# A change to a kernel

A Trainium2 kernel in raw Bass. Each change is traced through the code before it is run; then its result is given, and at the end why.

## The inputs

From the reference program:

~~~python
D_MODEL = 1024
BATCH = 1
SEQ = 2048
DEPTH = 1
N_META = 16
MLA_HEADS = 4
QK_NOPE_DIM = 128
QK_ROPE_DIM = 64
QK_HEAD_DIM = QK_NOPE_DIM + QK_ROPE_DIM
V_HEAD_DIM = 128
Q_LORA_RANK = 256
KV_LORA_RANK = 256
ROPE_THETA = 10000.0
Q_BLOCK = 128
DN_HEADS = 4
DN_HEAD_DIM = 128
DN_WIDTH = DN_HEADS * DN_HEAD_DIM
DN_CONV_WIDTH = 4
DN_CHUNK = 64
MIX_WIDTH = MLA_HEADS * V_HEAD_DIM + DN_WIDTH
IN_COLS = Q_LORA_RANK + KV_LORA_RANK + QK_ROPE_DIM + 3 * DN_WIDTH + DN_WIDTH + 2 * DN_HEADS
D_FF = 2816
FFN_CONV_WIDTH = 3
NORM_EPS = 1e-6
kernel_name = "hymba_mla_gdn_convglu_layer"
_drawn_inputs = setup_inputs
def setup_inputs(seed: int = 0) -> dict:
    key = jax.random.key(seed)
    ks = jax.random.split(key, 26)
    f32 = jnp.float32
    nrm = lambda k, shape, scale: jax.random.normal(k, shape, f32) * scale
    gain = lambda k, shape: 1.0 + 0.02 * jax.random.normal(k, shape, f32)
    Ld = DEPTH
    dt = jnp.exp(jax.random.uniform(ks[14], (Ld, DN_HEADS), f32, math.log(1e-3), math.log(1e-1)))
    return {
        "x": nrm(ks[0], (BATCH, SEQ, D_MODEL), 1.0),
        "meta_tokens": nrm(ks[1], (N_META, D_MODEL), 1.0),
        "attn_norm_w": gain(ks[2], (Ld, D_MODEL)),
        "w_in": nrm(ks[3], (Ld, D_MODEL, IN_COLS), D_MODEL ** -0.5),
        "q_a_norm_w": gain(ks[4], (Ld, Q_LORA_RANK)),
        "w_q_b": nrm(ks[5], (Ld, Q_LORA_RANK, MLA_HEADS * QK_HEAD_DIM), Q_LORA_RANK ** -0.5),
        "kv_a_norm_w": gain(ks[6], (Ld, KV_LORA_RANK)),
        "w_kv_b": nrm(ks[7], (Ld, KV_LORA_RANK, MLA_HEADS * (QK_NOPE_DIM + V_HEAD_DIM)), KV_LORA_RANK ** -0.5),
        "q_norm_w": gain(ks[8], (Ld, QK_HEAD_DIM)),
        "k_norm_w": gain(ks[9], (Ld, QK_HEAD_DIM)),
        "mla_out_norm_w": gain(ks[10], (Ld, V_HEAD_DIM)),
        "dn_conv_w": nrm(ks[11], (Ld, DN_CONV_WIDTH, 3 * DN_WIDTH), DN_CONV_WIDTH ** -0.5),
        "dn_A_log": jnp.log(jax.random.uniform(ks[12], (Ld, DN_HEADS), f32, 1.0, 16.0)),
        "dn_dt_bias": dt + jnp.log(-jnp.expm1(-dt)),
        "dn_out_norm_w": gain(ks[13], (Ld, DN_HEAD_DIM)),
        "w_out": nrm(ks[15], (Ld, MIX_WIDTH, D_MODEL), MIX_WIDTH ** -0.5),
        "ffn_norm_w": gain(ks[16], (Ld, D_MODEL)),
        "w_gate": nrm(ks[17], (Ld, D_MODEL, D_FF), D_MODEL ** -0.5),
        "w_up": nrm(ks[18], (Ld, D_MODEL, D_FF), D_MODEL ** -0.5),
        "ffn_conv_w": nrm(ks[19], (Ld, FFN_CONV_WIDTH, D_FF), FFN_CONV_WIDTH ** -0.5),
        "ffn_conv_b": nrm(ks[20], (Ld, D_FF), 0.01),
        "w_down": nrm(ks[21], (Ld, D_FF, D_MODEL), D_FF ** -0.5),
    }
def setup_inputs(seed=0):
    import zlib
    import numpy as np
    out = dict(_drawn_inputs(seed))
    spreads = {}
    factors = {'q_a_norm_w': 4.972,
     'kv_a_norm_w': 2.909,
     'q_norm_w': 4.541,
     'k_norm_w': 4.69,
     'mla_out_norm_w': 11.256,
     'dn_out_norm_w': 21.721,
     'ffn_norm_w': 4.694,
     'ffn_conv_b': 27.318}
    for name, (base, spread) in spreads.items():
        noise = np.random.default_rng([zlib.crc32(name.encode()), seed]).standard_normal(out[name].shape)
        drawn = base * np.exp(spread * noise) if base else spread * noise
        out[name] = __import__('jax').numpy.asarray(drawn.astype(out[name].dtype))
    for name, factor in factors.items():
        out[name] = (out[name] * factor).astype(out[name].dtype)
    return out
~~~

## The kernel

This version passes the check below. Parts that the changes do not touch are left out, as marked.

~~~python
from contextlib import ExitStack
import numpy as np
import concourse.bass as bass
from concourse import mybir
F32 = mybir.dt.float32
F32R = mybir.dt.float32r
ALU = mybir.AluOpType
ACT = mybir.ActivationFunctionType
AX = mybir.AxisListType
P = 128
SEQ = 2048
N_META = 16
L = N_META + SEQ
TILES = -(-L // P)
LP = TILES * P
D = 1024
KD = D // P
HEADS = 4
NOPE, ROPE, VD = 128, 64, 128
# ... lines 20 to 23 left out
CHUNK = 64
DN_PAD = (-N_META) % CHUNK
# ... lines 26 to 30 left out
TOKW = 2 * LORA + DNW + ROPE + 2 * HEADS
# ... lines 32 to 34 left out
def tiles(eng, n, front, mid, back=None):
    def at(t):
        return (t, t % 2, t // 2)
    def step(t, nxt, prev):
        if nxt is not None and front:
            front(*nxt)
        if mid:
            mid(*t)
        if prev is not None and back:
            back(*prev)
    if front:
        front(*at(0))
    step(at(0), at(1), None)
    turns = (n - 2) // 2
    with eng.Fori(0, turns) as p:
        even, odd, even2, odd2 = (2 * p, 0, p), (2 * p + 1, 1, p), (2 * p + 2, 0, p + 1), (2 * p + 3, 1, p + 1)
        step(odd, even2, even)
        step(even2, odd2, odd)
    for t in range(2 * turns + 1, n):
        step(at(t), at(t + 1) if t + 1 < n else None, at(t - 1))
    if back:
        back(*at(n - 1))
def steps(eng, n, *parts):
    first, last = min(o for o, _ in parts), max(o for o, _ in parts)
    start = 1 - first + (1 - first) % 2
    def single(t):
        for o, part in parts:
            if 0 <= t + o < n:
                part(t + o, (t + o) % 2, (t + o) // 2)
    for t in range(-last, start):
        single(t)
    turns = (n - 1 - last - start) // 2
    with eng.Fori(0, turns) as p:
        for i in range(2):
            for o, part in parts:
                t = start + i + o
                part(2 * p + t, t % 2, p + t // 2)
    for t in range(start + 2 * turns, n - first):
        single(t)
# ... lines 74 to 84 left out
def f(ap):
    return ap.bitcast(F32)
# ... lines 87 to 91 left out
def stage_project(nc, A, S):
    with ExitStack() as ctx:
        r = Room(nc, ctx, "pj")
        w_hi = r.sb("w_hi", [P, KD, TOKW], F32R)
        w_lo = r.sb("w_lo", [P, KD, TOKW], F32R)
        w_raw = [r.sb(f"w_raw{i}", [P, TOKW]) for i in range(2)]
# ... lines 98 to 102 left out
        u_hi = [r.sb(f"u_hi{i}", [P, KD, P], F32R) for i in range(2)]
        u_lo = [r.sb(f"u_lo{i}", [P, KD, P], F32R) for i in range(2)]
# ... lines 105 to 107 left out
        pT = r.ps("pT", [P, KD, P])
        pP = [r.ps(f"pP{i}", [P, 3, 512]) for i in range(2)]
        w_loaded, w_half, w_ready = r.sems("w_loaded"), r.sem("w_half"), r.sem("w_ready")
        consts, id_made, head_loaded = r.sem("consts"), r.sem("id_made"), r.sem("head_loaded")
        x_loaded, x_sum, x_root, x_inv = r.sems("x_loaded"), r.sems("x_sum"), r.sems("x_root"), r.sems("x_inv")
        xn_ready, turned, hi_ready, u_ready = r.sems("xn_ready"), r.sems("turned"), r.sems("hi_ready"), r.sem("u_ready")
        projected, tok_ready = r.sems("projected"), r.sems("tok_ready")
# ... lines 115 to 117 left out
        def _(sp):
            sp.dma_start(gain[:, :], A["attn_norm_w"][0:1, :].to_broadcast([P, D])).then_inc(consts, 16)
            def load(t, s, u):
                sp.wait_ge(xn_ready[s], u)
                if isinstance(t, int) and t == 0:
                    sp.dma_start(xt[0][0:N_META, :], A["meta_tokens"]).then_inc(head_loaded, 16)
                    sp.dma_start(xt[0][N_META:P, :], A["x"][0, 0:P - N_META, :]).then_inc(x_loaded[0], 16)
                elif isinstance(t, int) and t == TILES - 1:
                    sp.dma_start(xt[s][0:L % P, :], A["x"][0, SEQ - L % P:SEQ, :]).then_inc(x_loaded[s], 16)
                else:
                    sp.dma_start(xt[s][:, :], A["x"][0, bass.ds(t * P - N_META, P), :]).then_inc(x_loaded[s], 16)
            def weights():
                for k in range(KD):
                    if k >= 2:
                        sp.wait_ge(w_ready, k - 1)
                    rows = slice(k * P, k * P + P)
                    w = A["w_in"][0, rows, :]
                    for to, of, n in ((0, 0, 2 * LORA), (2 * LORA, C_Z, DNW), (2 * LORA + DNW, C_KPE, ROPE),
# ... lines 136 to 144 stand in the diff
        def _(pool):
            make_identity(pool, ident, id_made)
            def store(t, s, u):
                cols = bass.ds(t * P, P)
                pool.wait_ge(u_ready, t + 1)
                pool.dma_start(S["uT"][0, :, :, cols], f(u_hi[s][:, :, :])).then_inc(u_stored[s], 16)
                pool.dma_start(S["uT"][1, :, :, cols], f(u_lo[s][:, :, :])).then_inc(u_stored[s], 16)
                pool.wait_ge(tok_ready[s], u + 1)
                pool.dma_start(S["tok"][cols, :], tok[s][:, :]).then_inc(tok_stored[s], 16)
            tiles(pool, TILES, None, store)
            for s in range(2):
                pool.wait_ge(u_stored[s], 32 * ((TILES + 1 - s) // 2))
                pool.wait_ge(tok_stored[s], 16 * ((TILES + 1 - s) // 2))
        @block.scalar
        def _(act):
            def split(k):
                act.wait_ge(w_loaded[k % 2], 64 * (k // 2 + 1))
                act.activation(w_hi[:, k, :], w_raw[k % 2][:, :], ACT.Copy).then_inc(w_half, 1)
            def front(t, s, u):
                if isinstance(t, int) and t == 0:
                    act.wait_ge(head_loaded, 16)
                    act.wait_ge(consts, 17)
                act.wait_ge(x_loaded[s], 16 * (u + 1))
                act.activation(junk[:, :], xt[s][:, :], ACT.Square, accum_out=ss[s][:, 0:1]).then_inc(x_sum[s], 1)
# ... lines 169 to 181 stand in the diff
                act.activation(tok[s][:, 0:1024].rearrange("p (b n) -> p b n", b=2), pP[s][:, 0:2, :], ACT.Copy)
                act.activation(tok[s][:, 1024:TOKW], pP[s][:, 2, 0:TOKW - 1024], ACT.Copy).then_inc(tok_ready[s], 1)
            tiles(act, TILES, front, mid, back)
        @block.vector
        def _(dve):
            dve.memset(eps[:, :], EPS).then_inc(consts, 1)
            dve.wait_ge(consts, 17)
            def front(t, s, u):
                dve.wait_ge(x_root[s], u + 1)
                dve.reciprocal(ss[s][:, 2:3], ss[s][:, 1:2]).then_inc(x_inv[s], 1)
                dve.wait_ge(x_inv[s], u + 1)
# ... lines 193 to 207 stand in the diff
            pe.wait_ge(id_made, 2)
            def turn(t, s, u):
                pe.wait_ge(xn_ready[s], u + 1)
                pe.wait_ge(u_ready, t)
                for k in range(KD):
                    m = pe.transpose(pT[:, k, :], xn[s][:, k * P:k * P + P], ident[:, :])
                m.then_inc(turned[s], 1)
            def multiply(t, s, u):
                pe.wait_ge(u_ready, t + 1)
                pe.wait_ge(tok_ready[s], u)
                for k in range(KD):
                    if isinstance(t, int) and t == 0:
                        pe.wait_ge(w_ready, k + 1)
                    for n_pass, (a, b) in enumerate(((u_hi, w_hi), (u_hi, w_lo), (u_lo, w_hi))):
                        for bank, lo, n in ((0, 0, 512), (1, 512, 512), (2, 1024, TOKW - 1024)):
                            m = pe.matmul(pP[s][:, bank, 0:n], a[s][:, k, :], b[:, k, lo:lo + n],
                                          start=(k == 0 and n_pass == 0), stop=(k == KD - 1 and n_pass == 2))
                m.then_inc(projected[s], 1)
            tiles(pe, TILES, None, turn, multiply)
def stage_qkv(nc, A, S):
    with ExitStack() as ctx:
        r = Room(nc, ctx, "qkv")
        QW, KVW = HEADS * QK, HEADS * (NOPE + VD)
        w_raw = r.sb("w_raw", [P, 2, QW + KVW])
        w_hi = r.sb("w_hi", [P, 2, QW + KVW], F32R)
        w_lo = r.sb("w_lo", [P, 2, QW + KVW], F32R)
        ident = r.sb("ident", [P, P])
# ... lines 235 to 266 left out
        consts, id_made, w_loaded = r.sem("consts"), r.sem("id_made"), r.sem("w_loaded")
        w_half, w_ready = r.sem("w_half"), r.sem("w_ready")
# ... lines 269 to 271 left out
        multiplied, q_out, kv_out = r.sems("multiplied"), r.sems("q_out"), r.sems("kv_out")
        squares, sums, sums_all, roots, inverses = r.sems("squares"), r.sems("sums"), r.sems("sums_all"), r.sems("roots"), r.sems("inverses")
        scaled, pool_step, q_rotated, k_turned, k_rotated = r.sems("scaled"), r.sem("pool_step"), r.sems("q_rotated"), r.sems("k_turned"), r.sems("k_rotated")
        turned, qx_ready, kx_ready, stored, v_stored = r.sems("turned"), r.sems("qx_ready"), r.sems("kx_ready"), r.sems("stored"), r.sems("v_stored")
        block = ctx.enter_context(nc.Block())
        @block.sync
        def _(sp):
            sp.dma_start(w_raw[:, :, 0:QW], A["w_q_b"][0].rearrange("(k p) n -> p k n", p=P)).then_inc(w_loaded, 16)
            sp.dma_start(w_raw[:, :, QW:], A["w_kv_b"][0].rearrange("(k p) n -> p k n", p=P)).then_inc(w_loaded, 16)
# ... lines 281 to 286 left out
            def load(t, s, u):
                rows = bass.ds(t * P, P)
                sp.wait_ge(latn_ready[s], u)
                sp.wait_ge(w_loaded, 32)
                sp.dma_start(lat[s][:, :], S["tok"][rows, 0:2 * LORA]).then_inc(loaded[s], 16)
                sp.dma_start(kpe[s][:, :], S["tok"][rows, 2 * LORA + DNW:2 * LORA + DNW + ROPE]).then_inc(loaded[s], 16)
            def load_tables(t, s, u):
                sp.wait_ge(k_rotated[s], u)
                sp.wait_ge(w_loaded, 32)
                sp.dma_start(trig[s][:, :, :], A["rope"][bass.ds(t * P, P), :, :]).then_inc(trig_loaded[s], 16)
            def store(t, s, u):
# ... lines 298 to 300 left out
                sp.wait_ge(w_loaded, 32)
                for x, to in ((qx, S["qT"]), (kx, S["kT"])):
                    sp.dma_start(to[:, 0:NOPE, cols].rearrange("h d t -> d h t"), x[s][:, 0:4, :]).then_inc(stored[s], 16)
                    for odd in range(2):
                        rows = slice(odd * ROPE, odd * ROPE + ROPE)
                        heads = to.rearrange("(g o) d t -> o g d t", o=2)[odd]
                        sp.dma_start(heads[:, NOPE:QK, cols].rearrange("g d t -> d g t"),
                                     x[s][rows, 4:6, :]).then_inc(stored[s], 16)
                sp.dma_start(S["v"][:, :, bass.ds(t, 1), :].rearrange("h p j d -> p (h j) d"), kv[s][:, :, NOPE:]).then_inc(v_stored[s], 16)
            steps(sp, TILES, (2, load), (1, load_tables), (-1, store))
            for s in range(2):
                sp.wait_ge(stored[s], 96 * ((TILES + 1 - s) // 2))
                sp.wait_ge(v_stored[s], 16 * ((TILES + 1 - s) // 2))
        @block.gpsimd
        def _(pool):
# ... lines 316 to 318 left out
            def rotate(t, s, u):
# ... lines 320 to 336 left out
                pool.tensor_tensor(kturn[:, 0:HALF], kprod[:, 0, :], kprod[:, 1, :], ALU.subtract)
                pool.tensor_tensor(kturn[:, HALF:], kprod[:, 2, :], kprod[:, 3, :], ALU.add).then_inc(k_turned[s], 1)
                pool.wait_ge(turned[s], u)
                pool.tensor_tensor(qrope[s][:, :, 0:HALF], qprod[:, 0, :, :], qprod[:, 1, :, :], ALU.subtract)
# ... lines 341 to 346 left out
            tiles(pool, TILES, None, rotate)
        @block.scalar
        def _(act):
            act.wait_ge(w_loaded, 32)
            act.activation(w_hi[:, :, :], w_raw[:, :, :], ACT.Copy).then_inc(w_half, 1)
# ... lines 352 to 363 left out
            def latents_hi(t, s, u):
                act.wait_ge(lat_turned[s], u + 1)
                act.wait_ge(multiplied[s], u)
                act.activation(l_hi[s][:, :, :], pL[:, :, :], ACT.Copy).then_inc(l_hi_ready[s], 1)
            def heads(t, s, u):
                act.wait_ge(multiplied[s], u + 1)
                act.wait_ge(scaled[s], u)
                act.wait_ge(v_stored[s], 16 * u)
                act.activation(q[s][:, :, :].rearrange("p h d -> p (h d)"), pQ[:, 0:QW], ACT.Copy).then_inc(q_out[s], 1)
                act.activation(kv[s][:, :, :].rearrange("p h d -> p (h d)"), pKV[:, :], ACT.Copy).then_inc(kv_out[s], 1)
# ... lines 374 to 382 left out
            def out(t, s, u):
                act.wait_ge(turned[s], u + 1)
                act.wait_ge(stored[s], 96 * u)
                act.activation(qx[s][:, 0:4, :], pX[:, 0, :, :], ACT.Copy, scale=nope_gain[:, 0:1])
                act.activation(qx[s][:, 4:6, :], pX[:, 2, 0:2, :], ACT.Copy).then_inc(qx_ready[s], 1)
            steps(act, TILES, (1, latents), (0, heads), (1, latents_hi), (0, head_roots), (-1, out))
        @block.vector
        def _(dve):
            dve.memset(eps[:, :], EPS).then_inc(consts, 1)
            dve.wait_ge(w_half, 1)
            dve.tensor_tensor(w_lo[:, :, :], w_raw[:, :, :], f(w_hi[:, :, :]), ALU.subtract).then_inc(w_ready, 1)
# ... lines 394 to 405 left out
            def latents_lo(t, s, u):
                dve.wait_ge(l_hi_ready[s], u + 1)
                dve.tensor_tensor(l_lo[s][:, :, :], pL[:, :, :], f(l_hi[s][:, :, :]), ALU.subtract).then_inc(l_ready[s], 1)
# ... lines 409 to 415 left out
            def scale(t, s, u):
# ... lines 417 to 419 left out
                dve.wait_ge(turned[s], u)
# ... lines 421 to 430 left out
            steps(dve, TILES, (1, latents), (0, heads), (1, latents_lo), (0, scale), (-1, out))
        @block.tensor
        def _(pe):
# ... lines 434 to 440 left out
            def heads(t, s, u):
                if isinstance(t, int) and t == 0:
                    pe.wait_ge(w_ready, 1)
                pe.wait_ge(l_ready[s], u + 1)
                pe.wait_ge(kv_out[1 - s], u + s)
                for to, w0, n, k0 in ((pQ[:, 0:512], 0, 512, 0), (pQ[:, 512:QW], 512, QW - 512, 0),
                                      (pKV[:, 0:512], QW, 512, 2), (pKV[:, 512:1024], QW + 512, 512, 2)):
                    for k in range(2):
                        for n_pass, (a, b) in enumerate(((l_hi, w_hi), (l_hi, w_lo), (l_lo, w_hi))):
                            m = pe.matmul(to, a[s][:, k0 + k, :], b[:, k, w0:w0 + n],
                                          start=(k == 0 and n_pass == 0), stop=(k == 1 and n_pass == 2))
                m.then_inc(multiplied[s], 1)
            def out(t, s, u):
# ... lines 454 to 463 left out
                m.then_inc(turned[s], 1)
            steps(pe, TILES, (0, heads), (1, latents), (-1, out))
def stage_conv(nc, A, S):
    with ExitStack() as ctx:
# ... lines 468 to 473 left out
        REST = YW - FULL * P
        u_hi = r.sb("u_hi", [P, KD, L], F32R)
        u_lo = r.sb("u_lo", [P, KD, L], F32R)
        w_raw = [r.sb(f"w_raw{i}", [P, KD, P]) for i in range(2)]
        w_hi = [r.sb(f"w_hi{i}", [P, KD, P], F32R) for i in range(2)]
        w_lo = [r.sb(f"w_lo{i}", [P, KD, P], F32R) for i in range(2)]
# ... lines 480 to 486 left out
        pT = [r.ps(f"pT{i}", [P, 4, P]) for i in range(2)]
        consts, id_made, taps_turned, zeroed = r.sem("consts"), r.sem("id_made"), r.sem("taps_turned"), r.sem("zeroed")
        taps_ready, u_loaded = r.sem("taps_ready"), r.sems("u_loaded", NG)
        w_loaded, w_half, w_ready = r.sems("w_loaded"), r.sems("w_half"), r.sems("w_ready")
        product, raw_out, conv_step = r.sems("product"), r.sems("raw_out", NG), r.sem("conv_step")
        convolved, active, turned = r.sems("convolved"), r.sems("active"), r.sems("turned")
# ... lines 493 to 497 left out
        def _(sp):
            sp.dma_start(taps_in[:, :], A["dn_conv_w"][0].rearrange("j (m p) -> (j m) p", p=P)).then_inc(consts, 16)
            def load(t, s, u):
                sp.wait_ge(w_ready[s], u)
                sp.wait_ge(consts, 16)
                sp.dma_start(w_raw[s][:, :, :], A["w_in"][0].rearrange("(k p) n -> p k n", p=P)[
                    :, :, bass.ds(C_QKV + t * P, P)]).then_inc(w_loaded[s], 16)
                if isinstance(t, int) and t == 0:
                    for g in range(NG):
                        part = slice(g * CG * N, (g + 1) * CG * N)
                        for k in range(KD):
                            sp.dma_start(f(u_hi[:, k, part]), S["uT"][0, :, k, part]).then_inc(u_loaded[g], 16)
                            sp.dma_start(f(u_lo[:, k, part]), S["uT"][1, :, k, part]).then_inc(u_loaded[g], 16)
# ... lines 511 to 525 left out
        def _(act):
            def split(t, s, u):
                act.wait_ge(w_loaded[s], 16 * (u + 1))
                act.wait_ge(product[s], NG * u)
                act.activation(w_hi[s][:, :, :], w_raw[s][:, :, :], ACT.Copy).then_inc(w_half[s], 1)
            def out(t, s, u):
                for g in range(NG):
# ... lines 533 to 535 left out
                    act.activation(raw[:, o:o + CG * N].rearrange("p (c n) -> p c n", c=CG),
                                   pG[g][:, :, 0:N], ACT.Copy).then_inc(raw_out[g], 1)
# ... lines 538 to 540 left out
            def copy(t, s, u):
                act.wait_ge(stored, 32 * t)
                for q, blocks in QUADS[0::2]:
                    act.wait_ge(turned[s], len(QUADS) * u + q + 1)
                    if q == len(QUADS) - 1:
                        act.wait_ge(out_dve, DVE_QUADS * (t + 1))
                    act.activation(ob[:, int(blocks[0]):int(blocks[-1]) + 1, :], pT[q % 2][:, 0:len(blocks), :],
                                   ACT.Copy).then_inc(out_act, 1)
            steps(act, MT, (1, split), (-1, silu), (0, out), (-1, copy))
        @block.vector
        def _(dve):
            dve.wait_ge(taps_turned, 1)
            dve.tensor_copy(taps[:, :], pT[0][:, 0, 0:TAPS * MT]).then_inc(taps_ready, 1)
            dve.wait_ge(taps_ready, 1)
            dve.wait_ge(zeroed, 3)
            def split(t, s, u):
                dve.wait_ge(w_half[s], u + 1)
                dve.tensor_tensor(w_lo[s][:, :, :], w_raw[s][:, :, :], f(w_hi[s][:, :, :]), ALU.subtract).then_inc(w_ready[s], 1)
            def convolve(t, s, u):
                for g in range(NG):
                    dve.wait_ge(raw_out[g], t + 1)
                dve.wait_ge(turned[s], len(QUADS) * u)
# ... lines 563 to 572 left out
            def out(t, s, u):
                dve.wait_ge(stored, 32 * t)
                for q, blocks in QUADS[1::2]:
                    dve.wait_ge(turned[s], len(QUADS) * u + q + 1)
                    dve.tensor_copy(ob[:, int(blocks[0]):int(blocks[-1]) + 1, :], pT[q % 2][:, 0:len(blocks), :]).then_inc(out_dve, 1)
            steps(dve, MT, (1, split), (-1, out), (0, convolve))
        @block.tensor
        def _(pe):
            pe.wait_ge(id_made, 2)
            pe.wait_ge(consts, 16)
            pe.transpose(pT[0][:, 0, 0:TAPS * MT], taps_in[:, :], ident[0:TAPS * MT, 0:TAPS * MT]).then_inc(taps_turned, 1)
            def multiply(t, s, u):
                pe.wait_ge(w_ready[s], u + 1)
# ... lines 586 to 596 left out
            def turn(t, s, u):
# ... lines 598 to 600 left out
                for q, blocks in QUADS:
# ... lines 602 to 608 left out
                    m.then_inc(turned[s], 1)
# ... lines 610 to 618 left out
HALVES = (slice(0, C2), slice(C2, P))
def stage_gates(nc, A, S):
    with ExitStack() as ctx:
# ... lines 622 to 626 left out
        only = [r.sb(f"only{i}", [P, P]) for i in range(2)]
# ... lines 628 to 653 left out
        sums, turned, stored = r.sem("sums"), r.sem("turned"), r.sem("stored")
        block = ctx.enter_context(nc.Block())
        @block.sync
        def _(sp):
            assert DN_PAD + N_META == CHUNK
            sp.wait_ge(cleared, 1)
            rows = S["tok"][:, TOKW - 2 * HEADS:TOKW]
# ... lines 661 to 725 left out
        def _(dve):
# ... lines 727 to 742 left out
            for hh in range(2):
                rows = HALVES[hh]
# ... lines 745 to 769 left out
def stage_intra(nc, A, S):
    with ExitStack() as ctx:
# ... lines 772 to 795 left out
        pT = [r.ps(f"pT{i}", [P, 2, 2, P]) for i in range(2)]
# ... lines 797 to 804 left out
        kd_ready, turned, kq_ready, qg_ready = (r.sems(x) for x in ("kd_ready", "turned", "kq_ready", "qg_ready"))
        kk, n_ready, nq_ready, n_turned, nt_out = (r.sems(x) for x in ("kk", "n_ready", "nq_ready", "n_turned", "nt_out"))
        x_ready, final_mm, w_out, u_out, all_out, stored = (
# ... lines 808 to 812 left out
        def _(sp):
            sp.dma_start(sc[:, :, :, :], S["sc"]).then_inc(consts, 16)
            def load(t, s, u):
                sp.wait_ge(qg_ready[s], u)
                sp.wait_ge(kd_ready[s], u)
                sp.wait_ge(consts, 16)
                rows = S["dtok"][bass.ds(t * P, P), :].rearrange("(c t) (e h d) -> h t c e d", c=2, h=2, d=P)
                for hh in range(2):
                    for c in range(2):
                        sp.dma_start(qkv[s][HALVES[hh], c, :, :], rows[hh, :, c]).then_inc(loaded[s], 16)
                sp.dma_start(grow[s][:, :, :].rearrange("p u n -> p (u n)"),
                             S["gcr"][bass.ds(t * UNITS, UNITS), :].rearrange("u n -> (u n)")
                             .unsqueeze(0).to_broadcast([P, UNITS * P])).then_inc(loaded[s], 16)
# ... lines 826 to 1019 left out
        def _(pe):
            pe.wait_ge(masks, 1)
            def turn(c):
# ... lines 1023 to 1081 left out
def stage_scan(nc, A, S):
    with ExitStack() as ctx:
# ... lines 1084 to 1097 left out
        def _(sp):
            sp.dma_start(egl[:, :, :, :], S["egl"]).then_inc(consts, 16)
            def load(t, s, u):
                sp.wait_ge(o_done[s], u)
                sp.wait_ge(consts, 16)
                sp.dma_start(prod[s][:, :, :, :], S["prod"][bass.ds(t, 1)].rearrange("a p g k n -> (a p) g k n")
                             ).then_inc(loaded[s], 16)
            def store(t, s, u):
                sp.wait_ge(o_out[s], u + 1)
                sp.wait_ge(consts, 16)
                rows = S["o_dn"][bass.ds(t * CHUNK, CHUNK), :].rearrange("t (g h d) -> h t g d", h=2, d=P)
# ... lines 1109 to 1123 left out
        def _(dve):
# ... lines 1125 to 1127 left out
            def scan(t, s, u):
                dve.wait_ge(o_done[1 - s], u + s)
                for gg in range(2):
                    dve.wait_ge(ws[gg], t + 1)
                    dve.tensor_tensor(vn[:, gg, :], prod[s][:, gg, U_, :], pW[gg][:, 0:P], ALU.subtract).then_inc(v_ready[gg], 1)
# ... lines 1133 to 1165 left out
def stage_attention(nc, A, S):
    with ExitStack() as ctx:
# ... lines 1168 to 1203 left out
        pT = [r.ps(f"pT{i}", [P, 4, P]) for i in range(2)]
# ... lines 1205 to 1259 left out
        def _(act):
            act.wait_ge(id_made, 2)
            def piece(n, slot, j, free):
                if j == 0:
                    act.wait_ge(k_loaded, 16 * (n + 1))
                    act.wait_ge(pv_done, free)
                    act.activation(k_hi[slot][:, :], k_raw[:, :], ACT.Copy).then_inc(kv_half, 1)
                elif j == 1:
                    act.wait_ge(kr_loaded, 32 * (n + 1))
                    act.activation(kr[slot][:, :], kr_raw[:, :], ACT.Copy).then_inc(kv_half, 1)
                else:
                    act.wait_ge(v_loaded, 16 * (n + 1))
                    act.activation(v[slot][:, :, 0, :], v_raw[:, :, :], ACT.Copy).then_inc(kv_half, 1)
            def group(p, gi):
# ... lines 1274 to 1277 left out
                act.activation(qr_hi[s][:, 0:n], qr_raw[s][:, 0:n], ACT.Copy).then_inc(q_half, 1)
# ... lines 1279 to 1291 left out
            def hi(p, b):
                for g in range(CH[b]):
                    m = BEFORE[b] + g
                    n = min(4, BLOCKS[b][1] + 1 - 4 * g)
                    act.wait_ge(t_done, CT * p + m + 1)
                    act.wait_ge(pv_done, CT * p + max(m - 1, 0))
                    act.activation(pt_hi[m % 2][:, 0:n, :], pT[m % 2][:, 0:n, :], ACT.Copy).then_inc(hi_done, 1)
                    if g == 0:
                        if b:
                            o2(p, b - 1)
                        if b + 1 < NB:
                            exp(p, b + 1)
            for j in range(3):
                piece(0, 0, j, 0)
            with act.Fori(0, TURNS) as p:
                group(p, 0)
                exp(p, 0)
                for b in range(NB):
                    if b in PIECE_AT:
                        slot, j = PIECE_AT[b]
                        piece(2 * p + 2 - slot, slot, j, CT * p + (0 if slot else BEFORE[TILES]))
                    if b in GROUP_AT:
                        group(p, GROUP_AT[b])
                    hi(p, b)
                o2(p, NB - 1)
        @block.vector
        def _(dve):
            dve.wait_ge(mask_made, 2)
            def piece(n, slot, j):
                dve.wait_ge(kv_half, 3 * n + j + 1)
                if j == 0:
                    o = dve.tensor_tensor(k_lo[slot][:, :], k_raw[:, :], f(k_hi[slot][:, :]), ALU.subtract)
                elif j == 1:
                    low = HALVES[1]
                    o = dve.tensor_tensor(kr[slot][low, :], kr_raw[low, :], f(kr[slot][low, :]), ALU.subtract)
                else:
                    o = dve.tensor_tensor(v[slot][:, :, 1, :], v_raw[:, :, :], f(v[slot][:, :, 0, :]), ALU.subtract)
                o.then_inc(kv_split, 1)
            def group(p, gi):
                s, n = gi % 2, min(4, TILES - 4 * (gi % QG)) * P
                dve.wait_ge(q_half, GT * p + gi + 1)
                dve.tensor_tensor(q_lo[s][:, 0:n], q_raw[s][:, 0:n], f(q_hi[s][:, 0:n]), ALU.subtract)
                dve.tensor_tensor(qr_lo[s][:, 0:n], qr_raw[s][0:ROPE, 0:n], f(qr_hi[s][0:ROPE, 0:n]),
                                  ALU.subtract).then_inc(q_ready, 1)
# ... lines 1336 to 1364 left out
            def lo(p, b, chunks):
                for g in chunks:
# ... lines 1367 to 1369 left out
                    dve.tensor_tensor(pt_lo[m % 2][:, 0:n, :], pT[m % 2][:, 0:n, :], f(pt_hi[m % 2][:, 0:n, :]),
                                      ALU.subtract).then_inc(lo_done, 1)
# ... lines 1372 to 1402 left out
        def _(pe):
# ... lines 1404 to 1421 left out
            def turn(p, b, g):
# ... lines 1423 to 1426 left out
                for j in range(4 * g, min(4 * g + 4, i + 1)):
                    t = pe.transpose(pT[m % 2][:, j - 4 * g, :], p_row[b % 2][:, j * P:j * P + P], ident[:, :])
# ... lines 1429 to 1442 left out
            with pe.Fori(0, TURNS) as p:
# ... lines 1444 to 1446 left out
                for b in range(NB):
                    ahead = CH[b + 2] if b + 2 < NB else 0
                    if b == 0:
                        turn(p, 0, 0)
                    for i in range(max(CH[b], ahead)):
                        if i < ahead:
                            scores(p, b + 2, i)
                        if i + 1 < CH[b]:
                            turn(p, b, i + 1)
                        elif i + 1 == CH[b] and b + 1 < NB:
                            turn(p, b + 1, 0)
                        if i < CH[b]:
                            values(p, b, i)
def stage_out(nc, A, S):
    with ExitStack() as ctx:
        r = Room(nc, ctx, "ot")
        NH = 2 * HEADS
        REST = L - (TILES - 1) * P
        w_hi = r.sb("w_hi", [P, KD, D], F32R)
        w_lo = r.sb("w_lo", [P, KD, D], F32R)
        w_raw = [r.sb(f"w_raw{i}", [P, D]) for i in range(4)]
# ... lines 1468 to 1478 left out
        m_hi = [r.sb(f"m_hi{i}", [P, KD, P], F32R) for i in range(2)]
# ... lines 1480 to 1486 left out
        u_hi = [r.sb(f"u_hi{i}", [P, KD, P], F32R) for i in range(2)]
        u_lo = [r.sb(f"u_lo{i}", [P, KD, P], F32R) for i in range(2)]
        pT = r.ps("pT", [P, KD, P])
        pU = r.ps("pU", [P, KD, P])
        pP = [r.ps(f"pP{i}", [P, 2, 512]) for i in range(2)]
        w_loaded, w_half, w_ready = r.sems("w_loaded", 4), r.sem("w_half"), r.sem("w_ready")
# ... lines 1493 to 1496 left out
        turned, m_half, m_ready = r.sems("turned"), r.sems("m_half"), r.sems("m_ready")
        multiplied, h2_ready, h2_sum, h2_log, h2_root = (
            r.sems(x) for x in ("multiplied", "h2_ready", "h2_sum", "h2_log", "h2_root"))
        xn_ready, xn_turned, u_half, u_ready = (r.sems(x) for x in ("xn_ready", "xn_turned", "u_half", "u_ready"))
# ... lines 1501 to 1503 left out
        def _(sp):
# ... lines 1505 to 1508 left out
            def load(t, s, u):
                rows = slice(0, P)
                mla, dn = bass.ds(t * P, P), bass.ds(t * P + DN_PAD, P)
                if isinstance(t, int) and t == TILES - 1:
                    rows, mla, dn = slice(0, REST), slice(t * P, L), slice(t * P + DN_PAD, L + DN_PAD)
                sp.wait_ge(mixed[s], u)
                sp.wait_ge(id_made, 2)
# ... lines 1516 to 1522 stand in the diff
                        sp.dma_start(w_raw[k % 4][:, :], A["w_out"][0, k * P:k * P + P, :]).then_inc(w_loaded[k % 4], 16)
            steps(sp, TILES, (2, load))
        @block.gpsimd
        def _(pool):
            make_identity(pool, ident, id_made)
            pool.dma_start(res[0][0:N_META, :], A["meta_tokens"]).then_inc(head_loaded, 16)
            pool.dma_start(res[0][N_META:P, :], A["x"][0, 0:P - N_META, :]).then_inc(res_loaded[0], 16)
            pool.dma_start(res[1][:, :], A["x"][0, P - N_META:2 * P - N_META, :]).then_inc(res_loaded[1], 16)
            pool.wait_ge(consts, 16 * (NH + 1))
            def gate(t, s, u):
# ... lines 1533 to 1543 left out
            def residual(t, s, u):
                if isinstance(t, int) and t + 2 >= TILES:
                    return
                pool.wait_ge(h2_ready[s], u + 1)
                if isinstance(t, int) and t + 2 == TILES - 1:
# ... lines 1549 to 1551 left out
            def store(t, s, u):
                cols = bass.ds(t * P, P)
                pool.wait_ge(u_ready[s], u + 1)
                pool.dma_start(S["u2T"][0, :, :, cols], f(u_hi[s][:, :, :])).then_inc(u_stored[s], 16)
                pool.dma_start(S["u2T"][1, :, :, cols], f(u_lo[s][:, :, :])).then_inc(u_stored[s], 16)
            steps(pool, TILES, (2, gate), (-2, store), (-1, residual))
            for s in range(2):
                pool.wait_ge(u_stored[s], 32 * ((TILES + 1 - s) // 2))
        @block.scalar
        def _(act):
            act.preload_act_table_set("natural_log_exp_and_others")
            act.wait_ge(eps_set, 1)
            def norm(t, s, u):
                act.wait_ge(y_loaded[s], 32 * (u + 1))
                act.wait_ge(summed[s], u)
                act.activation(sq[s][:, :, :], y[s][:, :, :], ACT.Square).then_inc(squared[s], 1)
                act.wait_ge(z_loaded[s], 16 * (u + 1))
                act.wait_ge(yg_ready[s], u)
                act.activation(ez[s][:, :], z[s][:, :], ACT.Exp, scale=-1.0).then_inc(z_exp[s], 1)
                act.wait_ge(summed[s], u + 1)
                act.activation(st[s][:, 1, :], st[s][:, 0, :], ACT.Ln, bias=eps[:, :], scale=1.0 / P).then_inc(logs[s], 1)
# ... lines 1573 to 1586 stand in the diff
                act.activation(u_hi[s][:, :, :], pU[:, :, :], ACT.Copy).then_inc(u_half[s], 1)
            def norm2(t, s, u):
                act.wait_ge(h2_ready[s], u + 1)
                act.dma_start(S["h2"][bass.ds(t * P, P), :], h2[s][:, :]).then_inc(h2_stored[s], 16)
                act.activation(junk[:, :], h2[s][:, :], ACT.Square, accum_out=st2[s][:, 0:1]).then_inc(h2_sum[s], 1)
                act.wait_ge(h2_sum[s], u + 1)
# ... lines 1593 to 1595 left out
            steps(act, TILES, (2, norm), (0, hi), (-1, norm2), (-2, u_part))
            for s in range(2):
                act.wait_ge(h2_stored[s], 16 * ((TILES + 1 - s) // 2))
        @block.vector
        def _(dve):
            dve.memset(eps[:, :], EPS).then_inc(eps_set, 1)
            dve.wait_ge(consts, 16 * (NH + 1))
            def norm(t, s, u):
                dve.wait_ge(squared[s], u + 1)
                dve.wait_ge(logs[s], u)
                dve.tensor_reduce(st[s][:, 0, :], sq[s][:, :, :], AX.X, ALU.add).then_inc(summed[s], 1)
                dve.wait_ge(z_exp[s], u + 1)
# ... lines 1608 to 1617 stand in the diff
                dve.wait_ge(turned[s], u)
                dve.tensor_tensor(mix[s][:, :].rearrange("p (h d) -> p h d", d=P), yg[s][:, :, :],
                                  st[s][:, 2, :].unsqueeze(2).to_broadcast([P, NH, P]), ALU.mult).then_inc(mixed[s], 1)
# ... lines 1621 to 1626 stand in the diff
            def norm2(t, s, u):
                dve.wait_ge(multiplied[s], u + 1)
                if isinstance(t, int) and t == 0:
                    dve.wait_ge(head_loaded, 16)
                dve.wait_ge(res_loaded[s], 16 * (u + 1))
                dve.wait_ge(h2_stored[s], 16 * u)
# ... lines 1633 to 1639 left out
            steps(dve, TILES, (1, scale), (2, norm), (0, lo), (-1, norm2), (-2, u_part), (-1, normed))
        @block.tensor
        def _(pe):
            pe.wait_ge(id_made, 2)
            def turn(t, s, u):
                pe.wait_ge(mixed[s], u + 1)
                pe.wait_ge(m_ready[1 - s], u + s)
                for k in range(KD):
                    m = pe.transpose(pT[:, k, :], mix[s][:, k * P:k * P + P], ident[:, :])
                m.then_inc(turned[s], 1)
            def turn2(t, s, u):
                pe.wait_ge(xn_ready[s], u + 1)
                pe.wait_ge(u_ready[1 - s], u + s)
# ... lines 1653 to 1655 left out
            def multiply(t, s, u):
                pe.wait_ge(m_ready[s], u + 1)
                pe.wait_ge(h2_ready[s], u)
                for k in range(KD):
                    if isinstance(t, int) and t == 0:
                        pe.wait_ge(w_ready, k + 1)
                    for n_pass, (a, b) in enumerate(((m_hi, w_hi), (m_hi, w_lo), (m_lo, w_hi))):
# ... lines 1663 to 1665 left out
                m.then_inc(multiplied[s], 1)
            steps(pe, TILES, (0, turn), (-1, multiply), (-2, turn2))
def stage_ffn(nc, A, S):
    with ExitStack() as ctx:
        r = Room(nc, ctx, "ff")
        B = 512
# ... lines 1672 to 1679 left out
        u_hi = r.sb("u_hi", [P, KD, B], F32R)
        u_lo = r.sb("u_lo", [P, KD, B], F32R)
        g_hi = r.sb("g_hi", [P, FT, B], F32R)
        g_lo = r.sb("g_lo", [P, FT, B], F32R)
        w_raw = [r.sb(f"w_raw{i}", [P, 2 * KD * P]) for i in range(2)]
        w_hi = [r.sb(f"w_hi{i}", [P, 2 * KD * P], F32R) for i in range(2)]
        w_lo = [r.sb(f"w_lo{i}", [P, 2 * KD * P], F32R) for i in range(2)]
# ... lines 1687 to 1702 left out
        w_loaded, w_half, w_ready, unit_done = (r.sems(x) for x in ("w_loaded", "w_half", "w_ready", "unit_done"))
# ... lines 1704 to 1708 left out
        def block_steps(eng, b, split, mid, back, down):
            w0, c0 = b * USES, b * (FT // 2)
            pairs = (FT - 2) // 2
            def step(t, s, u, prev):
                if split:
                    split(*((t + 1, 1 - s, w0 + u + s)))
                if mid:
                    mid(t, s, c0 + u)
                if prev is not None and back:
                    back(*prev)
            if split:
                split(0, 0, w0)
# ... lines 1721 to 1727 left out
            for j in range(DOWN):
                if split and j + 1 < DOWN:
                    n = FT + j + 1
                    split(n, n % 2, w0 + n // 2)
# ... lines 1732 to 1739 left out
        def _(sp):
# ... lines 1741 to 1744 left out
            def load(n, s, u):
                sp.wait_ge(unit_done[s], u)
                sp.wait_ge(consts, 64)
                if isinstance(n, int) and n >= FT:
                    j = n - FT
                    cols = slice(j // HS * 512, j // HS * 512 + 512)
                    for i in range(2):
                        ft = 2 * (j % HS) + i
                        sp.dma_start(w_raw[s][:, i * 512:i * 512 + 512],
                                     A["w_down"][0, ft * P:ft * P + P, cols]).then_inc(w_loaded[s], 16)
                else:
                    for i, name in enumerate(("w_gate", "w_up")):
                        sp.dma_start(w_raw[s][:, i * D:i * D + D].rearrange("p (k n) -> p k n", n=P),
                                     A[name][0].rearrange("(k p) n -> p k n", p=P)[:, :, bass.ds(n * P, P)]
                                     ).then_inc(w_loaded[s], 16)
            all_blocks(sp, lambda b: block_steps(sp, b, load, None, None, None))
        @block.gpsimd
        def _(pool):
            make_identity(pool, ident, id_made)
            for b in range(BLOCKS):
                cols = slice(N_META + b * B, N_META + b * B + B)
                if b == 0:
                    for k in range(KD):
                        pool.dma_start(f(u_hi[:, k, :]), S["u2T"][0, :, k, cols]).then_inc(u_loaded, 16)
                        pool.dma_start(f(u_lo[:, k, :]), S["u2T"][1, :, k, cols]).then_inc(u_loaded, 16)
                for half in range(2):
# ... lines 1771 to 1774 left out
                    if half == 0 and b + 1 < BLOCKS:
# ... lines 1776 to 1778 left out
                        for k in range(KD):
                            pool.dma_start(f(u_hi[:, k, :]), S["u2T"][0, :, k, nxt]).then_inc(u_loaded, 16)
                            pool.dma_start(f(u_lo[:, k, :]), S["u2T"][1, :, k, nxt]).then_inc(u_loaded, 16)
# ... lines 1782 to 1786 left out
        def _(act):
            act.wait_ge(id_made, 2)
            def split(n, s, u):
                w = D if isinstance(n, int) and n >= FT else 2 * D
                act.wait_ge(w_loaded[s], 32 * (u + 1))
                act.wait_ge(unit_done[s], u)
                act.activation(w_hi[s][:, 0:w], w_raw[s][:, 0:w], ACT.Copy).then_inc(w_half[s], 1)
            def run(b):
                def gate(t, s, c):
                    act.wait_ge(gate_done[s], c + 1)
                    act.wait_ge(convolved[s], c)
                    act.activation(gb[s][:, HALO:B], pG[s][:, 0:B - HALO], ACT.Copy)
                    before = pD[s][:, 0:HALO] if isinstance(b, int) else halo[:, bass.ds(t, 1), :].rearrange("p a n -> p (a n)")
                    act.activation(gb[s][:, 0:HALO], before, ACT.Copy).then_inc(halo_used[s], 1)
                    act.wait_ge(halo_used[s], c + 1)
                    act.activation(gb[s][:, B:], pG[s][:, B - HALO:], ACT.Copy)
                    act.activation(halo[:, bass.ds(t, 1), :].rearrange("p a n -> p (a n)"), pG[s][:, B - HALO:], ACT.Copy).then_inc(gate_out[s], 1)
                def silu(t, s, c):
# ... lines 1805 to 1807 left out
                    act.activation(g_hi[:, bass.ds(t, 1), :].rearrange("p a n -> p (a n)"), g[s][:, :],
                                   ACT.Copy).then_inc(g_half[s], 1)
                block_steps(act, b, split, gate, silu, None)
            all_blocks(act, run)
        @block.vector
        def _(dve):
# ... lines 1814 to 1818 left out
            def split(n, s, u):
                w = D if isinstance(n, int) and n >= FT else 2 * D
                dve.wait_ge(w_half[s], u + 1)
                dve.tensor_tensor(w_lo[s][:, 0:w], w_raw[s][:, 0:w], f(w_hi[s][:, 0:w]), ALU.subtract).then_inc(w_ready[s], 1)
            def run(b):
# ... lines 1824 to 1833 left out
                def glu(t, s, c):
# ... lines 1835 to 1840 left out
                    dve.tensor_tensor(g_lo[:, one, :].rearrange("p a n -> p (a n)"), g[s][:, :],
                                      f(g_hi[:, one, :].rearrange("p a n -> p (a n)")), ALU.subtract).then_inc(g_ready[s], 1)
# ... lines 1843 to 1852 left out
        def _(pe):
# ... lines 1854 to 1859 left out
            def run(b):
                w0 = b * USES
                def gate_up(t, s, c):
# ... lines 1863 to 1865 left out
                    pe.wait_ge(w_ready[s], u + 1)
# ... lines 1867 to 1878 left out
                def down(j):
                    s, half, first = j % 2, j // HS, 2 * (j % HS)
                    pe.wait_ge(w_ready[s], w0 + (FT + j) // 2 + 1)
# ... lines 1882 to 1897 left out
def build(nc, A, S, only=None):
    for name, stage in STAGES:
        if only is None or name in only:
# ... lines 1901 to 1918 left out
def declare(nc, arrays):
    A = {name: nc.dram_tensor(f"in_{name}", arrays[f"in_{name}"].shape, F32, kind="ExternalInput").ap()
         for name in _INS + ["rope"]}
    A["out"] = nc.dram_tensor("out", (1, SEQ, D), F32, kind="ExternalOutput").ap()
    S = {name: nc.dram_tensor(f"scr_{name}", shape, F32, kind="Internal").ap() for name, shape in SCRATCH.items()}
# ... lines 1924 to 1933 left out
~~~

## The check

Each version is built for the chip and then run in the instruction-level simulator with its race detector on. The run must end, and the outputs must be finite and agree with the reference within bounds. A version can fail by a data race, a semaphore race, a deadlock, NaN or inf, wrong values, a read of memory that it has not written, or a refusal by the build. The simulator fills memory that was never written with NaN and refuses most reads of bytes that still belong to an earlier tile.

## Change 1, to the kernel above

~~~diff
--- before.py
+++ after.py
@@ -136,9 +136,10 @@
                                       (2 * LORA + DNW + ROPE, C_AB, 2 * HEADS)):
                         sp.dma_start(w_raw[k % 2][:, to:to + n], w[:, of:of + n]).then_inc(w_loaded[k % 2], 16)
             load(0, 0, 0)
+            load(1, 1, 0)
             weights()
             def later(t, s, u):
-                if not (isinstance(t, int) and t == 0):
+                if not (isinstance(t, int) and t < 2):
                     load(t, s, u)
             tiles(sp, TILES, later, None)
         @block.gpsimd
@@ -169,13 +170,13 @@
                 act.wait_ge(x_sum[s], u + 1)
                 act.activation(ss[s][:, 1:2], ss[s][:, 0:1], ACT.Sqrt, bias=eps[:, :],
                                scale=1.0 / D).then_inc(x_root[s], 1)
-                if isinstance(t, int) and t == 0:
-                    for k in range(KD):
-                        split(k)
             def mid(t, s, u):
                 act.wait_ge(turned[s], u + 1)
                 act.wait_ge(u_stored[s], 32 * u)
                 act.activation(u_hi[s][:, :, :], pT[:, :, :], ACT.Copy).then_inc(hi_ready[s], 1)
+                if isinstance(t, int) and t == 0:
+                    for k in range(KD):
+                        split(k)
             def back(t, s, u):
                 act.wait_ge(projected[s], u + 1)
                 act.wait_ge(tok_stored[s], 16 * u)
@@ -193,15 +194,15 @@
                 dve.wait_ge(turned[s], u)
                 dve.scalar_tensor_tensor(out=xn[s][:, :], in0=xt[s][:, :], scalar=ss[s][:, 2:3], in1=gain[:, :],
                                          op0=ALU.mult, op1=ALU.mult).then_inc(xn_ready[s], 1)
+            def mid(t, s, u):
+                dve.wait_ge(hi_ready[s], u + 1)
+                dve.wait_ge(projected[s], u)
+                dve.tensor_tensor(u_lo[s][:, :, :], pT[:, :, :], f(u_hi[s][:, :, :]), ALU.subtract).then_inc(u_ready, 1)
                 if isinstance(t, int) and t == 0:
                     for k in range(KD):
                         dve.wait_ge(w_half, k + 1)
                         dve.tensor_tensor(w_lo[:, k, :], w_raw[k % 2][:, :], f(w_hi[:, k, :]),
                                           ALU.subtract).then_inc(w_ready, 1)
-            def mid(t, s, u):
-                dve.wait_ge(hi_ready[s], u + 1)
-                dve.wait_ge(projected[s], u)
-                dve.tensor_tensor(u_lo[s][:, :, :], pT[:, :, :], f(u_hi[s][:, :, :]), ALU.subtract).then_inc(u_ready, 1)
             tiles(dve, TILES, front, mid)
         @block.tensor
         def _(pe):
@@ -1516,7 +1517,7 @@
                 sp.dma_start(y[s][rows, 0:HEADS, :], S["o_mla"][mla, :].rearrange("t (h d) -> t h d", d=P)).then_inc(y_loaded[s], 16)
                 sp.dma_start(y[s][rows, HEADS:, :], S["o_dn"][dn, :].rearrange("t (h d) -> t h d", d=P)).then_inc(y_loaded[s], 16)
                 sp.dma_start(z[s][rows, :], S["tok"][mla, 2 * LORA:2 * LORA + DNW]).then_inc(z_loaded[s], 16)
-                if isinstance(t, int) and t == 0:
+                if isinstance(t, int) and t == 1:
                     for k in range(KD):
                         if k >= 4:
                             sp.wait_ge(w_ready, k - 3)
@@ -1573,14 +1574,14 @@
                 act.wait_ge(mixed[s], u)
                 act.wait_ge(logs[s], u + 1)
                 act.activation(st[s][:, 2, :], st[s][:, 1, :], ACT.Exp, scale=-0.5).then_inc(rooted[s], 1)
+            def hi(t, s, u):
+                act.wait_ge(turned[s], u + 1)
+                act.wait_ge(multiplied[s], u)
+                act.activation(m_hi[s][:, :, :], pT[:, :, :], ACT.Copy).then_inc(m_half[s], 1)
                 if isinstance(t, int) and t == 0:
                     for k in range(KD):
                         act.wait_ge(w_loaded[k % 4], 16 * (k // 4 + 1))
                         act.activation(w_hi[:, k, :], w_raw[k % 4][:, :], ACT.Copy).then_inc(w_half, 1)
-            def hi(t, s, u):
-                act.wait_ge(turned[s], u + 1)
-                act.wait_ge(multiplied[s], u)
-                act.activation(m_hi[s][:, :, :], pT[:, :, :], ACT.Copy).then_inc(m_half[s], 1)
             def u_part(t, s, u):
                 act.wait_ge(xn_turned[s], u + 1)
                 act.wait_ge(u_stored[s], 32 * u)
@@ -1608,10 +1609,6 @@
                 dve.tensor_scalar(ez[s][:, :], ez[s][:, :], 3e38, 1.0, ALU.min, ALU.add).then_inc(z_one, 1)
                 dve.wait_ge(z_one, t + 1)
                 dve.reciprocal(ez[s][:, :], ez[s][:, :]).then_inc(z_inv[s], 1)
-                if isinstance(t, int) and t == 0:
-                    for k in range(KD):
-                        dve.wait_ge(w_half, k + 1)
-                        dve.tensor_tensor(w_lo[:, k, :], w_raw[k % 4][:, :], f(w_hi[:, k, :]), ALU.subtract).then_inc(w_ready, 1)
             def scale(t, s, u):
                 dve.wait_ge(yg_ready[s], u + 1)
                 dve.wait_ge(rooted[s], u + 1)
@@ -1621,6 +1618,10 @@
             def lo(t, s, u):
                 dve.wait_ge(m_half[s], u + 1)
                 dve.tensor_tensor(m_lo[s][:, :, :], pT[:, :, :], f(m_hi[s][:, :, :]), ALU.subtract).then_inc(m_ready[s], 1)
+                if isinstance(t, int) and t == 0:
+                    for k in range(KD):
+                        dve.wait_ge(w_half, k + 1)
+                        dve.tensor_tensor(w_lo[:, k, :], w_raw[k % 4][:, :], f(w_hi[:, k, :]), ALU.subtract).then_inc(w_ready, 1)
             def u_part(t, s, u):
                 dve.wait_ge(u_half[s], u + 1)
                 dve.tensor_tensor(u_lo[s][:, :, :], pU[:, :, :], f(u_hi[s][:, :, :]), ALU.subtract).then_inc(u_ready[s], 1)
~~~

### Trace

1. Hunks in order.
 - Project, sync: `load(1, 1, 0)` goes ahead of `weights()`; `later` skips t < 2. Touches `xt[1]`, `x_loaded[1]`.
 - Project, scalar: the eight `split(k)` move from `front(0)` to the end of `mid(0)`. Touches `w_hi`, `w_half`.
 - Project, vector: the `w_lo` loop moves from `front(0)` to after the `u_ready` increment in `mid(0)`. Touches `w_lo`, `w_ready`.
 - Out, sync: the weight loads move from `load(0)` to `load(1)`.
 - Out, scalar: the `w_hi` copies move from `norm(0)`'s successor to the end of `hi(0)`.
 - Out, vector: the `w_lo` loop moves from `norm(0)` to the end of `lo(0)`.

2. Project sync. L = 2064, so TILES = 17 and `tiles` has turns = 7. `front(0)` and `front(1)` are called with ints and skipped; the loop loads 2 to 15 and the tail loads 16. `load(1,1,0)` waits `xn_ready[1] >= 0` and reads x rows from 112. Each tile is loaded once.

3. Can project stall? Vector and scalar order is front(0), front(1), mid(0). `front(1)` needs `x_loaded[1]`, now issued before `weights()`. `weights()` stops at k = 2 for `w_ready >= 1`, which comes from vector `mid(0)`; that needs `hi_ready[0]`, hence `turned[0]`, hence `xn_ready[0]`. None of these needs k = 2. No cycle here. The `w_raw` slot for k = 2 is refilled after `w_ready` 1, which follows the scalar read through `w_half`.

4. Who orders PE's reads of `w_hi` and `w_lo`? `multiply` has `pe.wait_ge(w_ready, k + 1)` under `isinstance(t, int) and t == 0`. PE runs `tiles(pe, TILES, None, turn, multiply)`, so `multiply` is `back`. `step(at(0), at(1), None)` has no prev; the first `back` is in the Fori, `step(odd, even2, even)` with `even = (2 * p, 0, p)`. There t is an expression of the loop register, not an int. The later int calls are t = 14, 15 and 16. So that wait is never emitted.

5. In the old code that did no harm: the vector engine made all eight `w_lo` slices in `front(0)`, ahead of the `u_lo` instruction whose `u_ready` PE waits for. The Trainium skill (PSUM) states that the VectorE queue is strict FIFO, and each slice also waited `w_half`, so `u_ready >= 1` covered both arrays.

6. Now `u_ready` goes to 1 before the first `w_lo` slice. At p = 0 PE does `turn(1)`: `xn_ready[1] >= 1`, `u_ready >= 1`. Then `multiply(0)`: `u_ready >= 1`, `tok_ready[0] >= 0`. The xn increment came from `front(1)`, earlier still. Nothing orders scalar's write of `w_hi[:, 0, :]`, issued after the `hi_ready` instruction, or vector's write of `w_lo[:, 0, :]`, with PE's matmuls. For k >= 2 the weights are not even loaded until `w_ready` rises, so PE can reach slices that are still unwritten. The conflict exists on every schedule, since no semaphore path links them.

7. Out sync: `steps(sp, TILES, (2, load))` gives start 0, so load(0) and load(1) are int calls and t == 1 is reached. `load(1)` then issues k = 0..3 and waits `w_ready >= 1` at k = 4. `load(2)` stands behind it.

8. Does something before `w_ready` 1 need `load(2)`? Scalar: `(2, norm)` precedes `(0, hi)`, so at t = 0 it runs `norm(2)` first: `y_loaded[0] >= 64`, which only load(2) brings. `hi(0)` with the `w_hi` copies is behind it. Vector at t = 0 runs scale(1), `norm(2)`, which waits `squared[0] >= 2` from scalar, then `lo(0)`. So `w_ready` stays 0, sync stays at k = 4, load(2) is never issued: a cycle on every schedule.

9. PE in the out stage: `multiply(0)` comes as an int from `steps` (start 4), so its `w_ready` waits do exist; only the project stage loses its order.

10. Two faults are certain: unordered weight reads in project and a cycle in out. Project is the producer of `tok` and `uT` that the later stages read, so its accesses come first. Its early matmuls meet `w_hi`/`w_lo` slices written or being written with no ordering, which the race detector should report; an unwritten read or NaN is the neighbouring form, the hang the later one. The forecast is a data race on the project weights.

Verdict before the run: it fails with a data race (chance of passing: 2 in 100).

### Result

The version failed with a data race.

~~~text
RaceCondition: Single-core race (core 0)
READ(pj_w_hi) without proper synchronization with prior op WRITE(pj_w_hi) which is Activation instruction #6, but this READ is only synchronized with Activation instructions through #5.
Prior Instruction I-228 : ACT Activation wait:S[pj_w_loaded0]>=64 out=[dt.float32r@pj_w_hi_set:[[8768, 128], [1, 1096]]] in=[dt.float32@pj_w_raw0_set:[[1096, 128], [1, 1096]], 0, 1, 0] func=ActivationFunctionType.Copy  update:S[pj_w_half]++1
Current Instruction I-413 :  PE Matmult wait:S[pj_tok_ready0]>=R[PE_PE_tiles_fori_390_i_snap_393] out=[dt.float32@pj_pP0_set:[[1536, 128], [1, 512]]] in=[dt.float32r@pj_w_hi_set:[[8768, 128], [1, 512]], dt.float32r@pj_u_hi0_set:[[1024, 128], [1, 128]]] start_tensor_calc=True stop_tensor_calc=False tile_size=(128, 128) tile_position=(0, 0) 
~~~

## Trying a fix

Steps 4 and 6: I-228, Activation #6, is `split(0)` writing `pj_w_hi`; I-413, PE's first `multiply`, is ordered only through #5, the `u_hi` copy behind `u_ready`. The wait must also be emitted for register t. Step 8's cycle, which lies beyond this message, is mended too.

~~~diff
--- before.py
+++ after.py
@@ -218,6 +218,5 @@
                 pe.wait_ge(tok_ready[s], u)
                 for k in range(KD):
-                    if isinstance(t, int) and t == 0:
-                        pe.wait_ge(w_ready, k + 1)
+                    pe.wait_ge(w_ready, k + 1)
                     for n_pass, (a, b) in enumerate(((u_hi, w_hi), (u_hi, w_lo), (u_lo, w_hi))):
                         for bank, lo, n in ((0, 0, 512), (1, 512, 512), (2, 1024, TOKW - 1024)):
@@ -1519,9 +1518,12 @@
                 sp.dma_start(z[s][rows, :], S["tok"][mla, 2 * LORA:2 * LORA + DNW]).then_inc(z_loaded[s], 16)
                 if isinstance(t, int) and t == 1:
-                    for k in range(KD):
-                        if k >= 4:
-                            sp.wait_ge(w_ready, k - 3)
+                    for k in range(4):
+                        sp.dma_start(w_raw[k][:, :], A["w_out"][0, k * P:k * P + P, :]).then_inc(w_loaded[k], 16)
+            def weights(t, s, u):
+                if isinstance(t, int) and t == 0:
+                    for k in range(4, KD):
+                        sp.wait_ge(w_ready, k - 3)
                         sp.dma_start(w_raw[k % 4][:, :], A["w_out"][0, k * P:k * P + P, :]).then_inc(w_loaded[k % 4], 16)
-            steps(sp, TILES, (2, load))
+            steps(sp, TILES, (2, load), (0, weights))
         @block.gpsimd
         def _(pool):
~~~

Every project `multiply` now waits `w_ready >= k + 1`, which covers `w_lo` and, through `w_half`, `w_hi`; none of its eight increments needs `multiply`. In out, `steps` now has start 2, so load(2) precedes integer `weights(0)`; `norm(2)` can finish, then `hi(0)` and `lo(0)` raise `w_ready`. Loads 4 to 15 run in six turns, 16 in the tail. The remaining risk is an unseen wait in the pool's `gate` or another left-out line. Chance of passing: 90 in 100.

The patched version passed the check.

The pass confirms the two hunks together; neither was run alone, and the patched version was not run on a chip. The patch cures both faults and keeps the change. Its `w_ready` waits also stand in every later `multiply`, where the count has already been reached: redundant, but they add no order. In the out stage only rows k >= 4 moved behind load(2). The forecast's caution about `gate` rested on left-out lines.

## Why change 1 failed

A wait guarded by `isinstance(t, int) and t == 0` is built only if that call gets a plain int, and `tiles` makes the first `back` call inside the Fori. Before the change PE's `u_ready` wait covered both weight arrays.

Results on a chip could be wrong too: the Trainium skill (Trainium Architecture — The Big Picture) says engines synchronize only through semaphores and calls unsynced concurrent access to the same memory a real hazard.

The trace in hindsight. The forecast of the trace was right, by the right cause. Steps 4 to 6 decided it: the register-valued t, the old cover by `u_ready`, and its loss.

Step 1 is false in "from `norm(0)`'s successor": the scalar engine's `steps` call lists only `norm`, `hi`, `norm2` and `u_part`, and the removed copies stood in `norm` itself.

The message settles the `w_hi` half; the `w_lo` half and the hang of step 8 follow from the code and were not shown by a run of their own. The patched version has no such cycle, because the sync engine issues load(2) before it first waits for the out stage's `w_ready`.

To carry over. When work moves behind a semaphore increment that another engine relied on, check that some other wait still orders the consumer after the work, and that this wait is really emitted: a wait guarded by `isinstance(t, int) and t == 0` vanishes if that first call falls inside the Fori.
